# A change to a kernel

A Trainium2 kernel in Tile. Each change is traced through the code before it is run; then its result is given, and at the end why.

## The inputs

From the reference program:

~~~python
D_MODEL = 1024
BATCH = 1
SEQ = 1024
DEPTH = 1
N_MIXERS = 4
N_HEADS = 16
HEAD_DIM = D_MODEL // N_HEADS
BLOCK_Q = 128
CHUNK = 128
GMLP_GROUPS = 8
GMLP_DIM = D_MODEL
LORA_W = 64
LORA_A = 64
LORA_G = 128
N_EXPERTS = 16
N_GROUPS = 4
EXPERTS_PER_GROUP = N_EXPERTS // N_GROUPS
TOP_K = 2
D_EXPERT = 512
ALPHA = (2 * DEPTH) ** 0.25
BETA = (8 * DEPTH) ** -0.25
LN_EPS = 1e-5
GN_EPS = 64e-5
kernel_name = "hybrid_fox_gmlp_stickbreak_rwkv7_grouped_moe"
~~~

The reference program's inputs, by name, type and shape:

~~~text
x: float32 [1, 1024, 1024]
ln1_g: float32 [1, 1024]
ln1_b: float32 [1, 1024]
ln2_g: float32 [1, 1024]
ln2_b: float32 [1, 1024]
fox_w_in: float32 [1, 1024, 4112]
fox_b_f: float32 [1, 16]
fox_w_out: float32 [1, 1024, 1024]
gm_w_in: float32 [0, 1024, 2048]
gm_b_in: float32 [0, 2048]
gm_ln_g: float32 [0, 1024]
gm_ln_b: float32 [0, 1024]
gm_w_s: float32 [0, 8, 128, 128]
gm_b_s: float32 [0, 8, 128]
gm_w_out: float32 [0, 1024, 1024]
sb_w_in: float32 [0, 1024, 3072]
sb_w_out: float32 [0, 1024, 1024]
rw_mu: float32 [0, 6, 1024]
rw_w_rkv: float32 [0, 3, 1024, 1024]
rw_w0: float32 [0, 1024]
rw_w1: float32 [0, 1024, 64]
rw_w2: float32 [0, 64, 1024]
rw_a0: float32 [0, 1024]
rw_a1: float32 [0, 1024, 64]
rw_a2: float32 [0, 64, 1024]
rw_g1: float32 [0, 1024, 128]
rw_g2: float32 [0, 128, 1024]
rw_k_k: float32 [0, 1024]
rw_k_a: float32 [0, 1024]
rw_r_k: float32 [0, 16, 64]
rw_gn_g: float32 [0, 1024]
rw_gn_b: float32 [0, 1024]
rw_w_out: float32 [0, 1024, 1024]
router_w: float32 [1024, 16]
router_b: float32 [16]
moe_w_gate: float32 [1, 16, 1024, 512]
moe_w_up: float32 [1, 16, 1024, 512]
moe_w_down: float32 [1, 16, 512, 1024]
~~~

## The kernel

This version passes the check below. Parts that the changes do not touch are left out, as marked.

~~~python
import math
from contextlib import ExitStack
import numpy as np
import concourse.bass as bass
import concourse.bacc as bacc
import concourse.tile as tile
from concourse import mybir
from concourse.bass_utils import run_bass_kernel_spmd
F32 = mybir.dt.float32
F16 = mybir.dt.float16
BF16 = mybir.dt.bfloat16
I32 = mybir.dt.int32
AF = mybir.ActivationFunctionType
OP = mybir.AluOpType
AX = mybir.AxisListType.X
PSUM = bass.MemoryType.PSUM
DRAM = bass.MemoryType.DRAM
S, D, H, HD = 1024, 1024, 16, 64
NT, KT, NP = S // 128, D // 128, H // 2
E, DE, NG, EG = 16, 512, 4, 4
FT = DE // 128
ALPHA = 2.0 ** 0.25
EPS = 1e-5
WS = 64.0
RWS = 1.0 / WS
PS = 16384.0
VW = 2 * HD + 2
CW = (16.0, 2.0 ** -4, 2.0 ** -12)
BIG = 1e30
CAP = 160
CH = 128
NA, CA, TA = 1, 80, 5
GS = 1024.0
QG = 2
EARLY = ((12, 5), (13, 6))
FETCH = (0,0,1,2,3,5,7,7)
LASTF = 7
NORM = {3:(((0,"vv"),),),4:(((1,"av"),),((2,"av"),),),6:(((4,"av"),),),7:(((3,"vm"),),((5,"av"),),),9:(((7,"ap"),),),11:(((6,"av"),),)}
LASTN = "av,vv".split(",")
ORDER_AT = (5, 7)
PEX = False
NCJ = -(-(S - CAP) // CH)
REG = CAP + NCJ * CH
SLOTS = 2 * S + NA * CA
MAXCH = max(min((SLOTS - k * (CAP + 1)) // CH, k * (NCJ - 1)) + k for k in range(1, E + 1) if k * (CAP + 1) <= SLOTS)
NAMES = ["x", "ln1_g", "ln1_b", "ln2_g", "ln2_b", "fox_w_in", "fox_b_f", "fox_w_out",
         "router_w", "router_b", "moe_w_gate", "moe_w_up", "moe_w_down"]
def dram_ap(t, offset, ap):
    return bass.AP(tensor=t.tensor, offset=t.offset + offset, ap=ap)
class Kern:
    def __init__(self, tc, I, out):
        self.tc, self.nc, self.I, self.out = tc, tc.nc, I, out
        self.fill_q = []
    def split(self, h, l, src, scale, he):
        nc = self.nc
        if he == "act":
            nc.scalar.activation(h, src, AF.Copy, scale=scale)
        else:
            nc.gpsimd.tensor_scalar(h, src, scale, 1.0, op0=OP.mult, op1=OP.mult)
        nc.vector.scalar_tensor_tensor(l, src, scale, h, op0=OP.mult, op1=OP.subtract)
    def tr(self, out, in_):
        n = in_.shape[0]
        self.nc.tensor.transpose(out, in_, self.identf[:n, :n])
    def fill(self, us):
        done = 0
        while us > done and self.fill_q:
            at = next((n for n, u in enumerate(self.fill_q) if len(u) < 3 or u[2] in self.turned[NP - 1]), None)
            if at is None:
                break
            c, f = self.fill_q.pop(at)[:2]
            f()
            done += c
        return done
    def flush(self):
        self.fill(1e9)
    def mm3(self, p, ah, al, bh, bl, first, last):
        nc = self.nc
        nc.tensor.matmul(p, ah, bh, start=first, stop=False)
        nc.tensor.matmul(p, ah, bl, start=False, stop=False)
        return nc.tensor.matmul(p, al, bh, start=False, stop=last)
    def consts(self, pool, tmp):
        nc = self.nc
        jp = tmp.tile([128, 128], I32, name="jp")
        nc.gpsimd.iota(jp, pattern=[[1, 128]], base=0, channel_multiplier=-1)
        self.identf = pool.tile([128, 128], F32, name="identf")
        nc.vector.tensor_scalar(self.identf, jp, 0.0, None, op0=OP.is_equal)
        self.identh = pool.tile([128, 128], F16, name="identh")
        nc.vector.tensor_copy(self.identh, self.identf)
        self.before = pool.tile([128, 128], BF16, name="before")
        nc.vector.tensor_scalar(self.before, jp, 0.0, None, op0=OP.is_gt)
        self.ones = pool.tile([128, 128], BF16, name="ones")
        nc.vector.memset(self.ones, 1.0)
    def front(self, pv, ps):
# ... lines 94 to 97 left out
        def load_x(t):
            xr[t] = pv.tile([128, D], F32, name="xr", bufs=3)
            nc.sync.dma_start(xr[t], x[t * 128:(t + 1) * 128, :])
        wv0, wv1 = ((pv.tile([128, KT, 512], F16, name=f"wvh{i}"), pv.tile([128, KT, 512], F16, name=f"wvl{i}"))
                    for i in range(2))
        def load_wv(half, wv, he):
            for k, m in ((0,1),(1,1),(2,1),(3,1),(4,2),(6,2)) if half == 0 else ((0, 2), (2, 2), (4, 2), (6, 2)):
                r = pv.tile([128, 2, 512], F32, name="wvr", bufs=4)[:, :m, :]
                ks = slice(k, k + m)
                nc.sync.dma_start(r, w_k[:, ks, 2048 + half * 512:2048 + (half + 1) * 512])
                self.split(wv[0][:, ks, :], wv[1][:, ks, :], r, WS, he)
        def transp_x(t):
            ts = slice(t * 128, (t + 1) * 128)
            if t >= 2:
                hl = pv.tile([128, 2, D], F16, name="xhl", bufs=2)
# ... lines 113 to 117 left out
            for c in range(2):
                p = ps.tile([128, 4, 128], F32, name="xp", bufs=2)
# ... lines 120 to 131 left out
        wfr = pv.tile([128, KT, H], F32, name="wfr")
        nc.sync.dma_start(wfr, w_k[:, :, 3072:3072 + H])
        bfb = pv.tile([128, H], F32, name="bfb")
        nc.sync.dma_start(bfb, dram_ap(I["fox_b_f"], 0, [[0, 128], [1, H]]))
        wfh = pv.tile([128, KT, H], F16, name="wfh")
        wfl = pv.tile([128, KT, H], F16, name="wfl")
        self.split(wfh, wfl, wfr, WS, "pool")
        pf = ps.tile([128, NT, H], F32, name="pf")
# ... lines 140 to 159 left out
        def sm(name):
            return pv.tile([128, NT, H], F32, name=name)
# ... lines 162 to 178 left out
        pc = ps.tile([H, 2, 512], F32, name="pc")
        for t in range(NT):
            self.tr(pc[:, t // 4, (t % 4) * 128:(t % 4 + 1) * 128], lf[:, t, :])
        lfT = pv.tile([H, S], F32, name="lfT")
        nc.vector.tensor_copy(lfT, pc.rearrange("p a b -> p (a b)"))
        zeros = pv.tile([H, 1], F32, name="zeros")
        nc.gpsimd.memset(zeros, 0.0)
        cT = pv.tile([H, S], F32, name="cT")
        nc.vector.tensor_tensor_scan(cT, lfT, zeros.to_broadcast([H, S]), 0.0, op0=OP.add, op1=OP.add)
        cp = pv.tile([H, 3, S], F16, name="cp")
        r1, r2 = (pv.tile([H, S], F32, name=f"cr{n}", tag="xr", bufs=3) for n in range(2))
# ... lines 190 to 195 left out
        zt = pv.tile([128, D], F32, name="zt")
        nc.gpsimd.memset(zt, 0.0)
        nc.sync.dma_start(self.acc[S:, :], zt)
    def v_units(self, t, half, wv):
# ... lines 200 to 202 left out
        def unit(k):
            if k == 0:
                st["p"] = self.psj.tile([128, 512], F32, name="pj", bufs=2)
# ... lines 206 to 216 left out
    QKG = [(0, 0), (1, 1024), (2, 3088)]
    def load_w(self, hp, step=None):
        nc = self.nc
        at = 0
        for n, off in self.QKG:
            h = self.wp.tile([128, KT, 128], F16, name="wh", bufs=3)
            l = self.wp.tile([128, KT, 128], F16, name="wl", bufs=3)
            self.W[hp, n] = (h, l)
            for c in range(2):
                def load(n=n, off=off, c=c):
                    r = self.wp.tile([128, 4, 128], F32, name="wr", bufs=3)
                    ks = slice(4 * c, 4 * c + 4)
                    nc.sync.dma_start(r, self.w_k[:, ks, off + hp * 128:off + (hp + 1) * 128])
                    return self.W[hp, n][0][:, ks, :], self.W[hp, n][1][:, ks, :], r
                if step is None:
                    self.split(*load(), WS, "pool")
                else:
                    self.load_split(load, step + (0, 2, 6, 8, 11, 13)[at])
                at += 1
    def load_split(self, load, step):
        def late(tiles):
            with self.tc.issue_after(self.mn.ins), self.tc.issue_after(self.gated.ins):
                self.split(*tiles, WS, "pool")
        self.later.append((step - 4, lambda: self.later.append((step, lambda t=load(): late(t)))))
    def load_c(self, hp):
        for j in range(2):
            o = (1 - j) * 64
            c = self.c_d[2 * hp + j]
            self.nc.sync.dma_start(self.QB[hp % 2][o + 3:o + 6, j, :], c)
            self.nc.sync.dma_start(self.KX[hp % 2][o:o + 3, 2 * j + 1, :], c)
    def bias_rows(self):
        nc, wk = self.nc, self.wk
        w = wk.tile([3, 2, S], F16, name="cw", tag="s", bufs=3)
        for n, sign in enumerate((1.0, -1.0)):
            nc.gpsimd.memset(w[:, n, :], sign * CW[0])
            for m in (1, 2):
                nc.gpsimd.affine_select(w[:, n, :], w[:, n, :], pattern=[[0, S]], compare_op=OP.is_gt,
                                        fill=sign * CW[m], base=m, channel_multiplier=-1)
        self.QB = [wk.tile([128, 2, S], F16, name=f"qb{n}") for n in range(2)]
        self.KX = [wk.tile([128, 4, S], F16, name=f"kx{n}") for n in range(2)]
        for q, k in zip(self.QB, self.KX):
            for j in range(2):
                o = (1 - j) * 64
                nc.gpsimd.memset(q[o:o + 64, j, :], 0.0)
                nc.vector.memset(k[o:o + 64, 2 * j + 1, :], 0.0)
                nc.sync.dma_start(q[o:o + 3, j, :], w[:, 0, :])
                nc.sync.dma_start(k[o + 3:o + 6, 2 * j + 1, :], w[:, 1, :])
        self.identb = wk.tile([128, 128], BF16, name="identb")
        nc.vector.tensor_copy(self.identb, self.identf)
        self.mask = wk.tile([128, 128], BF16, name="mask")
        nc.vector.tensor_scalar(self.mask, self.before, BIG, None, op0=OP.mult)
    def proj_units(self, hp):
        nc, wk = self.nc, self.wk
        st = {}
        def unit(n, c, k):
            h, l = self.W[hp, n]
            cs = slice(c * 512, (c + 1) * 512)
            if k == 0:
                st["p"] = self.psj.tile([128, 512], F32, name="pj", bufs=2)
            p = st["p"]
            if n < 2:
                self.mm3(p, h[:, k, :], l[:, k, :], self.xTh[:, k, cs], self.xTl[:, k, cs],
                         k == 0, k == KT - 1)
            else:
                t = k // 2
                ts = slice(c * 512 + t * 128, c * 512 + (t + 1) * 128)
                for kk in range(k % 2 * 4, k % 2 * 4 + 4):
                    self.mm3(p[:, t * 128:(t + 1) * 128], self.xTh[:, kk, ts], self.xTl[:, kk, ts],
                             h[:, kk, :], l[:, kk, :], kk == 0, kk == KT - 1)
            if k < KT - 1:
                return
            with self.tc.high_priority():
                evac(n, c, p, cs)
        def evac(n, c, p, cs):
            if n == 2:
                sg = self.SG[hp, c] = wk.tile([128, 512], F32, name="sg", bufs=3)
                nc.scalar.activation(sg, p, AF.Tanh, scale=0.5 * RWS)
                nc.gpsimd.tensor_scalar(sg, sg, 0.5, 0.5, op0=OP.mult, op1=OP.add)
                return
            if n == 0 and c == 0:
                self.QA[hp] = wk.tile([128, 2, S], F16, name="qa", bufs=2)
            sc = -RWS * HD ** -0.5 if n == 0 else RWS
            for j in range(2):
                a, o = (slice(h * 64, (h + 1) * 64) for h in (j, 1 - j))
                if n == 0:
                    hi = self.QA[hp][a, j, cs]
                    nc.scalar.activation(hi, p[a], AF.Copy, scale=sc)
                    nc.vector.scalar_tensor_tensor(self.QB[hp % 2][a, j, cs], p[a], sc, hi, op0=OP.mult, op1=OP.subtract)
                    nc.scalar.activation(self.QA[hp][o, j, cs], p[a], AF.Copy, scale=sc)
                else:
                    hi = self.KX[hp % 2][a, 2 * j:2 * j + 2, cs]
                    nc.scalar.activation(hi, p[a, None, :].to_broadcast([64, 2, 512]), AF.Copy, scale=sc)
                    nc.vector.scalar_tensor_tensor(self.KX[hp % 2][o, 2 * j, cs], p[a], sc, hi[:, 0, :], op0=OP.mult,
                                                   op1=OP.subtract)
        return [(0.66, lambda n=n, c=c, k=k: unit(n, c, k)) for n in range(3) for c in range(2)
                for k in range(KT)]
    def attn_s(self, hp, i, j, ps):
        nc, wk = self.nc, self.wk
        n = (i + 1) * 128
        qb = slice(i * 128, (i + 1) * 128)
        sp = ps.tile([128, S], F32, name="sp", bufs=2)
        for c in range((n + 511) // 512):
            ks = slice(512 * c, min(n, 512 * (c + 1)))
            nc.tensor.matmul(sp[:, ks], self.QA[hp][:, j, qb], self.KX[hp % 2][:, 2 * j, ks], start=True, stop=False)
            nc.tensor.matmul(sp[:, ks], self.QB[hp % 2][:, j, qb], self.KX[hp % 2][:, 2 * j + 1, ks], start=False,
                             stop=ks.stop < n)
        nc.tensor.matmul(sp[:, n - 128:n], self.identb, self.mask, start=False, stop=True)
        mn = wk.tile([128, 1], F32, name="mn", bufs=4)
        self.mn = nc.vector.tensor_reduce(mn, sp[:, :n], axis=AX, op=OP.min)
        s = wk.tile([128, S], F32, name="s", bufs=3)
        nc.scalar.activation(s[:, :n], sp[:, :n], AF.Exp, scale=-1.0, bias=mn)
        hl = wk.tile([128, 2 * S], F16, name="hl", bufs=3)[:, :2 * n]
        nc.scalar.activation(hl[:, :n], s[:, :n], AF.Copy, scale=PS)
        nc.vector.scalar_tensor_tensor(hl[:, n:], s[:, :n], PS, hl[:, :n], op0=OP.mult, op1=OP.subtract)
        pT = wk.tile([128, 2 * NT, 128], F16, name="pT", bufs=5)[:, :2 * (i + 1), :]
        nc.sync.dma_start_transpose(pT, hl)
        return pT
    def attn_o(self, hp, i, j, pT, ps):
        nc, wk = self.nc, self.wk
        hd = 2 * hp + j
        nb = QG if hp < NP - 1 else 1
        if i % nb == 0 and j == 0:
            self.o_ps = ps.tile([128, QG, 2, HD + 1], F32, name="ops", bufs=2)
        V = self.V[hd // 8]
        vo = hd % 8 * VW
        vh, vl = slice(vo, vo + HD + 1), slice(vo + HD + 2, vo + VW)
        o = self.o_ps[:, i % nb, j, :]
        for b in range(i + 1):
            nc.tensor.matmul(o, pT[:, b, :], V[b][:, vh], start=(b == 0), stop=False)
            nc.tensor.matmul(o[:, :HD], pT[:, b, :], V[b][:, vl], start=False, stop=False)
            nc.tensor.matmul(o, pT[:, i + 1 + b, :], V[b][:, vh], start=False, stop=(b == i))
        if j == 0 or i % nb < nb - 1:
            return
        T = self.o_ps[:, :nb]
        r = wk.tile([128, QG, 2, 1], F32, name="ro", bufs=2)[:, :nb]
        nc.vector.reciprocal(r, T[:, :, :, HD:])
        x = wk.tile([128, QG, 2, HD], F32, name="ox", bufs=1)[:, :nb]
        nc.vector.tensor_tensor(x, T[:, :, :, :HD], r.to_broadcast([128, nb, 2, HD]), op=OP.mult)
        sg = self.SG[hp, i // 4].rearrange("p (a b c) -> p a b c", b=2, c=HD)[:, (i + 1 - nb) % 4:i % 4 + 1]
        self.gated = nc.gpsimd.tensor_tensor(x, x, sg, op=OP.mult)
        gh, gl = (wk.tile([128, QG, 2, HD], F16, name=f"g{n}", bufs=2)[:, :nb] for n in "hl")
        nc.scalar.activation(gh, x, AF.Copy)
        nc.gpsimd.tensor_tensor(gl, x, gh, op=OP.subtract)
        ts = slice((i + 1 - nb) * 128, (i + 1) * 128)
        def turn():
            for g, oT in ((gh, self.oTh), (gl, self.oTl)):
                nc.sync.dma_start_transpose(oT[:, hp, ts].rearrange("p (a b) -> p a b", b=128),
                                            g.rearrange("p a b c -> p (a b c)"))
            self.turned[hp].add(i)
        self.later.append((self.now + 2, turn))
    def pairs(self, ps):
        LA = 4
        self.bias_rows()
        self.later = []
        todo = [(hp, i, j) for hp in range(NP) for i in ((0,1,6,7,2,3,4,5) if hp < NP - 1 else range(NT)) for j in range(2)]
        per = len(todo) // NP
        self.load_c(0)
        self.fill_q += self.proj_units(0)
        self.load_w(1)
        gates = 2 * KT
        step = (3 * gates * 0.66 + 0.195 * sum(range(1, NT + 1)) * 2) / per
        due = step
        ready = {}
        def start(n):
            if n < len(todo):
                hp = todo[n][0]
                if n % per == 0:
                    while len(self.fill_q) > gates:
                        self.fill(0.1)
                    if hp + 1 < NP:
                        self.load_c(hp + 1)
                        if hp + 2 < NP:
                            self.load_w(hp + 2, n - LA + 11)
                        self.fill_q += self.proj_units(hp + 1)
                ready[n] = self.attn_s(*todo[n], ps)
        for n in range(LA):
            start(n)
        for n, (hp, i, j) in enumerate(todo):
            if n == per * (NP - 1):
                self.flush()
                self.wp_guard.__exit__(None, None, None)
                self.mid_begin()
                for t in range(4):
                    self.fill_q += [u + (t,) if k == KT - 1 else u for k, u in enumerate(self.out_units(t, 0))]
                step, due = 2.3, 0
            start(n + LA)
            if n >= per * (NP - 1):
                due += step - 0.085 * (i + 1) - (0.11 * (todo[n + LA][1] + 1) if n + LA < len(todo) else 0)
                due -= self.fill(due)
            elif n + LA < len(todo):
                due += step - 0.085 * (i + 1) - 0.11 * (todo[n + LA][1] + 1)
                due -= self.fill(due)
            self.now = n
            for at in sorted(self.later, key=lambda t: t[0]):
                if at[0] <= n or n > per * (NP - 1):
                    self.later.remove(at)
                    at[1]()
            self.attn_o(hp, i, j, ready.pop(n), ps)
            if hp in (4, 5) and n % 4 == 0:
                self.load_wo0((n - 4 * per) // 4)
        while self.later:
            self.later.pop(0)[1]()
        self.flush()
    def mid_begin(self):
        tc, nc, I = self.tc, self.nc, self.I
        p2 = self.p2 = self.st.enter_context(tc.tile_pool(name="p2", bufs=1, side="left", reuse_waits="tile"))
        w1 = self.big.tile([128, 2, KT, 512], F16, name="wo1", tag="xTh")
        self.wo[1] = (w1[:, 0], w1[:, 1])
        for k in range(0, KT, 2):
            r = self.wk.tile([128, 2, 512], F32, name="wor", tag="qa", bufs=2)
            nc.sync.dma_start(r, self.wo_k[:, k:k + 2, 512:])
            self.split(w1[:, 0, k:k + 2, :], w1[:, 1, k:k + 2, :], r, WS, "act" if k % 4 else "pool")
        ring = self.big.tile([128, 4, D], F32, name="ring", tag="xTl")
        self.RES = {t: ring[:, t, :] for t in range(4)}
        self.XA = {}
        self.gb = [p2.tile([128, D], F32, name=f"gb{i}") for i in range(2)]
        for t, n in zip(self.gb, ("ln1_g", "ln1_b")):
            nc.sync.dma_start(t, dram_ap(I[n], 0, [[0, 128], [1, D]]))
        self.rw = p2.tile([128, KT, E], F32, name="rw", tag="xh", bufs=2)
        nc.sync.dma_start(self.rw, I["router_w"].rearrange("(k p) e -> p k e", p=128))
        self.rwh, self.rwl = (p2.tile([128, KT, E], F16, name=n) for n in ("rwh", "rwl"))
        self.split(self.rwh, self.rwl, self.rw, WS, "pool")
        self.rb = p2.tile([128, E], F32, name="rb")
        nc.sync.dma_start(self.rb, dram_ap(I["router_b"], 0, [[0, 128], [1, E]]))
        def io(name, n, pattern, base, cm=0, dt=F32):
            t = p2.tile([128, n], dt, name=name)
            nc.gpsimd.iota(t, pattern=pattern, base=base, channel_multiplier=cm,
                           allow_small_or_imprecise_dtypes=True)
            return t
        self.wdesc = io("wdesc", E, [[-1, E]], E)
        self.wasc = io("wasc", E, [[1, E]], 1)
        self.tokid = io("tokid", NT, [[128, NT]], 0, 1, F16)
        self.place = io("place", CAP, [[1, CAP]], 0, 0, F16)
        self.spare = io("spare", 1, [[0, 1]], S, 1)
        self.tg = p2.tile([128, NT, 2, 4], F16, name="tg")
        nc.gpsimd.memset(self.tg[:, :, :, 1], 1.0)
        nc.gpsimd.tensor_copy(self.tg[:, :, :, 0], self.tokid[:, :, None].to_broadcast([128, NT, 2]))
        self.oh = p2.tile([128, NT, 2, E], BF16, name="ohs")
        self.rank = p2.tile([128, NT, 2], F32, name="rank")
        self.asum = None
        self.LA, self.LG, self.idx, self.dst, self.gate, self.HH = {}, {}, {}, {}, {}, {}
    def load_wo0(self, k):
        nc = self.nc
        if k == 0:
            w0 = self.big.tile([128, 2, KT, 512], F16, name="wo0", tag="v0")
            self.wo[0] = (w0[:, 0], w0[:, 1])
        def load():
            r = self.wp.tile([128, 512], F32, name="wr", bufs=3)
            nc.sync.dma_start(r, self.wo_k[:, k, :512])
            return self.wo[0][0][:, k, :], self.wo[0][1][:, k, :], r
        self.load_split(load, self.now + 4)
    def out_units(self, t, c):
# ... lines 469 to 471 left out
        def unit(k):
            if k == 0:
                self.OP[t, c] = self.psj.tile([128, 512], F32, name="pj", bufs=2)
# ... lines 475 to 477 left out
            if k == KT - 1:
                xa = self.p2.tile([128, 512], F32, name="xh", bufs=2)
# ... lines 480 to 491 left out
    def ln(self, res, eps, cut):
        nc, pool, (g, b) = self.nc, self.p2, self.gb
        st = pool.tile([128, 2, 6], F32, name="bst", bufs=2)
        for c in range(2):
            nc.vector.bn_stats(st[:, c, :], res[:, c * 512:(c + 1) * 512])
        mv = pool.tile([128, 2], F32, name="mv", bufs=2)
        nc.vector.bn_aggr(mv, st)
        mean = mv[:, 0:1]
        v, vh, y, a = (pool.tile([128, 1], F32, name=n, bufs=2) for n in ("lv", "lvh", "ly", "la"))
# ... lines 501 to 504 left out
        for _ in range(3):
# ... lines 506 to 509 left out
    def norm1(self, t):
        nc = self.nc
        res = self.RES[t]
        cut = [slice(0, D // 2), slice(D // 2, D)] if t >= 7 else [slice(0, D)]
        self.ln(res, EPS * WS * WS, cut)
        ts = slice(t * 128, (t + 1) * 128)
        hl = self.hl = self.p2.tile([128, 2, D], F16, name="hlr", bufs=1)
        for c in cut:
            nc.scalar.activation(hl[:, 0, c], res[:, c], AF.Copy)
            nc.vector.tensor_tensor(hl[:, 1, c], res[:, c], hl[:, 0, c], op=OP.subtract)
        (nc.scalar if t >= 6 else nc.sync).dma_start(self.hl_d[ts, :], hl.rearrange("p a d -> p (a d)"))
    def logits(self, t, tiles):
        nc, ps = self.nc, self.psr
        if t == tiles[0]:
            self.PR = ps.tile([128, 2 * len(tiles) + 12, E], F32, name="pr", bufs=1)
        hT = self.p2b.tile([128, 2 * KT, 128], F16, name="hT", bufs=1)
# ... lines 526 to 529 left out
        else:
            for c in range(2):
                p = ps.tile([128, 2, KT // 2, 128], F16, name="tp", bufs=2)
# ... lines 533 to 539 left out
    def route(self, tiles):
        nc, p2, ps = self.nc, self.p2b, self.psr
        nt, t0 = len(tiles), tiles[0]
        lg, rk = self.PR[:, :nt], self.PR[:, nt:2 * nt]
        def sm(name, shape=(E,), dt=F32):
            return p2.tile([128, nt] + list(shape), dt, name=name, bufs=1)
        def bt(c):
            return c[:, None, :].to_broadcast([128, nt, c.shape[-1]])
        V = nc.vector
# ... lines 549 to 569 left out
        def v4(a):
            return a.rearrange("p t (a b) -> p t a b", b=EG)
        def f4(a):
            return a.rearrange("p t a b -> p t (a b)")
        def bc(a):
            return a[:, :, :, None].to_broadcast([128, nt, NG, EG])
# ... lines 576 to 591 left out
        ns = self.p2.tile([128, E], F32, name="asums")
        self.asum = self.p2.tile([128, E], BF16, name="asum", bufs=2)
# ... lines 594 to 608 left out
        for q in (0, 1, 2) if prev is None else (2,0,1):
# ... lines 610 to 615 left out
            if prev is None:
                self.LA[q] = p2.tile([128, E], F32, name=f"la{q}")
                V.tensor_copy(self.LA[q][:m, :ne], ll)
            else:
                self.idx[o] = p2.tile([128, E], I32, name=f"idx{q}")
                self.indexed = V.tensor_tensor(self.idx[o][:m, :ne], ll, self.LA[q][:m, :ne], op=OP.add)
        if prev is None:
            self.idxa = p2.tile([128, NA], I32, name="idxa")
# ... lines 624 to 634 left out
        og = p2.tile([128, nt, 2, 3, E], F16, name="og", tag="pd")
# ... lines 636 to 638 left out
        for q in (0, 1, 2) if prev is None else (2,0,1):
# ... lines 640 to 645 left out
            if prev is None:
                self.LG[q] = p2.tile([128, 3, E], F32, name=f"lg{q}")
# ... lines 648 to 653 left out
    def targets(self, key, m, ne, idx, lg):
        nc, p2 = self.nc, self.p2b
        dst = self.dst[key] = p2.tile([128, ne], I32, name=f"dst{key}")
        gate = self.gate[key] = p2.tile([128, ne], F32, name=f"gate{key}")
        e = p2.tile([128, E], F32, name="dste", bufs=2)[:m, :ne]
        nc.vector.tensor_scalar(e, lg[:m, 0, :ne], 0.0, self.spare[:m, :], op0=OP.is_equal, op1=OP.mult)
        nc.vector.tensor_tensor(dst[:m, :], e, idx[:m, :ne], op=OP.add)
        nc.vector.tensor_tensor(gate[:m, :], lg[:m, 1, :ne], lg[:m, 2, :ne], op=OP.add)
        nc.vector.tensor_scalar(gate[:m, :], gate[:m, :], RWS / GS, None, op0=OP.mult)
    def pad(self):
        nc, p2 = self.nc, self.p2
        tot = self.psr.tile([128, E], F32, name="tot", tag="pr", bufs=1)
        nc.tensor.matmul(tot, self.ones, self.asum, start=True, stop=True)
        d, m = (self.p2b.tile([128, NA], F32, name=n) for n in ("padd", "padm"))
        nc.vector.tensor_scalar(d, tot[:, :NA], -1.0, float(CA), op0=OP.mult, op1=OP.add)
        nc.vector.tensor_scalar(m, d, 0.0, self.identf[:, 0:1], op0=OP.max, op1=OP.mult)
        ns = p2.tile([128, E], BF16, name="asum", bufs=2)
        nc.vector.tensor_copy(ns, self.asum)
        nc.vector.tensor_tensor(ns[:, :NA], self.asum[:, :NA], m, op=OP.add)
        self.asum = ns
    def load_chunk(self, n):
# ... lines 675 to 683 left out
        h = pool.tile(shape, F16, name=f"mh{kind}{sfx}")
        l = pool.tile(shape, F16, name=f"ml{kind}{sfx}")
        nk = 1024 // shape[2]
        for c in range(shape[1] // nk):
            if n == 3 * NA:
                if c % 2 == 0:
                    both = self.p3b.tile([128, 2, nk, shape[2]], F32, name="raww", tag=("mh2b", "ml2b")[c // 2])
                r = both[:, c % 2]
            else:
                r = self.p3a.tile([128, nk, shape[2]], F32, name="raw", tag="raw", bufs=5)
# ... lines 694 to 703 left out
    JOBS = [(e, 0, CA) for e in range(NA)] + [(e, CA, CAP - CA) for e in range(NA)] + [(e, 0, CAP) for e in range(NA, E)]
    @staticmethod
    def parts(job):
        e, o, n = job
        return [(o + a, min(128, n - a)) for a in range(0, n, 128)]
    LISTS = [(0, 128, E), (128, CAP - 128, E), (CA, CAP - CA, NA)]
    def gather_first(self, xg):
# ... lines 711 to 713 left out
        xT = self.XT[job] = self.p2b.tile([128, 2 * KT, n], F16, name="xT0")
# ... lines 715 to 717 left out
        for c in range(0, 2 * KT, 8):
            p = self.psr.tile([128, 8, n], F16, name="xq", tag="tp", bufs=2)
# ... lines 720 to 722 left out
    def gather(self, job):
        nc = self.nc
        e, jo, jn = job
        xT = self.p3b.tile([128, 2 * KT, CAP], F16, name="xT", bufs=2)[:, :, :jn]
        for q, (o, n) in enumerate(self.parts(job)):
            xg = self.p3b.tile([128, 2 * D], F16, name=f"xg{q}", bufs=2)
# ... lines 729 to 734 left out
            for c in range(8 if n > 64 and e >= NA else 0, 2 * KT, 8):
                p = self.psr.tile([128, 8, n], F16, name="xq", tag="tp", bufs=2)
# ... lines 737 to 740 left out
    def up_mm(self, gu, job, f):
        e, jo, n = job
        gh, gl = self.MW[3 * e]
        uh, ul = self.MW[3 * e + 1]
        xT = self.XT[job]
        fs = slice(f * 128, (f + 1) * 128)
        for q, (wh, wl) in enumerate(((gh, gl), (uh, ul))):
            for k in range(KT):
                self.mm3(gu[:, q, :], wh[:, k, fs], wl[:, k, fs], xT[:, k, :], xT[:, KT + k, :],
                         k == 0, k == KT - 1)
    def up(self, job, f, ps):
        nc, p3b = self.nc, self.p3b
        e, jo, n = job
        if f == 0:
            self.HH[job] = p3b.tile([128, FT, 2, n], F16, name="hh", bufs=2)
        hh, hl = self.HH[job][:, :, 0, :], self.HH[job][:, :, 1, :]
        fs = slice(f * 128, (f + 1) * 128)
        gu = ps.tile([128, 2, n], F32, name="gu", bufs=3)
        with self.tc.issue_after(self.exp_in.ins) if e < NA and jo == 0 and f >= 2 else ExitStack():
            self.up_mm(gu, job, f)
        t = p3b.tile([128, n], F32, name="t", bufs=2)
        a = p3b.tile([128, n], F32, name="a", bufs=2)
# ... lines 763 to 767 left out
    def down(self, job, ps):
# ... lines 769 to 776 left out
        if big:
            (o, n), = big
            mb = slice(o - jo, o - jo + n)
            p = ps.tile([128, 2, 512], F32, name="yp", bufs=1)
        first = job in self.JOBS[:NA]
        for cc in ((0,), (1,)) if end or first else ((0, 1),):
# ... lines 783 to 791 left out
          if 1:
            if big and 1 in cc:
                if last:
                    self.last_rows(job, o, n, [p[:n, c, :] for c in range(2)])
                else:
                    yr = p3b.tile([128, D], F32, name="yr0", bufs=1)
# ... lines 798 to 806 left out
    def down_small(self, job, o, n):
# ... lines 808 to 813 left out
        yT = self.YT[job] = p3b.tile([128, KT, n], F32, name="yT", bufs=1)
        if n > 32:
            p = self.psr.tile([128, KT, n], F32, name="yp2", tag="pr", bufs=1)
# ... lines 817 to 821 left out
        else:
            p = self.psr.tile([128, KT, 2, n], F32, name="yp2", tag="pr", bufs=1)
# ... lines 824 to 829 left out
            yl = self.p2b.tile([128, KT, n], F32, name="yl", tag="pd", bufs=1)
            nc.scalar.activation(yl, p[:, :, 1, :], AF.Copy)
            nc.vector.tensor_tensor(yT, p[:, :, 0, :], yl, op=OP.add)
    def key(self, job, o):
        return "a" if job in self.JOBS[:NA] else o
    def part_gate(self, job, o, n):
        return self.gate[self.key(job, o)][:n, job[0]:job[0] + 1]
    def add_rows(self, job, o, n, yr):
        self.nc.gpsimd.indirect_dma_start(
            out=self.acc, out_offset=bass.IndirectOffsetOnAxis(ap=self.dst[self.key(job, o)][:n, job[0]:job[0] + 1], axis=0),
            in_=yr[:n, :], in_offset=None, compute_op=OP.add)
    def rows(self, job):
        nc, p3b, ps = self.nc, self.p3b, self.psr
        for o, n in self.parts(job):
# ... lines 844 to 846 left out
            yr = None if job == self.JOBS[-1] else p3b.tile([64, D], F32, name="yr1", bufs=1)
            pq = []
            for c in range(2):
                p = ps.tile([64, 512], F32, name="yq", tag="tp", bufs=2)
# ... lines 851 to 860 left out
    def slots(self):
        nc, p3, ps = self.nc, self.p2, self.psr
        def sm(name, shape, dt=F32):
            return p3.tile([128] + shape, dt, name=name, bufs=1)
        tot = ps.tile([128, E], F32, name="tot", tag="pr", bufs=1)
# ... lines 866 to 875 left out
        exc = p3.tile([128, E, NCJ], F32, name="exc", tag="lim", bufs=1)
        nc.vector.tensor_tensor(exc, inc, val, op=OP.subtract)
        self.exc, self.val, self.inc, self.zero = exc, val, inc, zero
        add = sm("add", [E])
        nc.gpsimd.iota(add, pattern=[[REG, E]], base=0, channel_multiplier=0, allow_small_or_imprecise_dtypes=True)
        pr, su = self.p2b.tile([128, NT * 2, E], F32, name="prd", tag="pd", bufs=1), sm("sum", [NT * 2])
# ... lines 882 to 886 left out
    def chunks(self):
        nc, p2, po = self.nc, self.p2, self.p3b
        self.lst = self.p2b.tile([2, 128], I32, name="lst")
        pid = po.tile([128, 1], F32, name="pid")
        nc.gpsimd.iota(pid, pattern=[[0, 1]], base=0, channel_multiplier=1, allow_small_or_imprecise_dtypes=True)
        fld = po.tile([128, 2, E, NCJ], F32, name="fld")
# ... lines 893 to 896 left out
        eq, dump, lf = po.tile([128, E, NCJ], F32, name="eq"), po.tile([128, E, NCJ], F32, name="edump"), po.tile([128, 2], F32, name="lf")
# ... lines 898 to 901 left out
        pl = self.psr.tile([128, 2, 128], F32, name="pl", tag="tp", bufs=2)
        self.tr(pl[0:2, 0, :], lf)
        nc.vector.tensor_copy(self.lst, pl[0:2, 0, :])
        onesf, diag = po.tile([128, 128], F32, name="onesf"), po.tile([128, 128], F32, name="diag")
# ... lines 906 to 908 left out
        self.vsb = self.p2b.tile([128, 128], F32, name="vsb")
        nc.vector.tensor_copy(self.vsb, pl[:, 1, :])
        self.nch = self.p2b.tile([1, 1], I32, name="nch")
        nc.vector.tensor_copy(self.nch, self.inc[0:1, E - 1, NCJ - 1:NCJ])
    def order(self):
        nc, V, p2, po = self.nc, self.nc.vector, self.p2, self.p3b
        A, q, C = (po.tile([128, NT, E], d, name=n) for n, d in (("ordA", F32), ("ordq", F32), ("ordC", BF16)))
        x, pos = po.tile([128, NT], F32, name="ordx"), po.tile([128, NT], F32, name="ordp")
# ... lines 917 to 920 left out
        rk = self.psr.tile([128, NT + 1, E], F32, name="ordr", tag="tp", bufs=2)
# ... lines 922 to 925 left out
        rks, inc = po.tile([128, NT + 1, E], F32, name="ordt"), po.tile([128, E], F32, name="ordi")
# ... lines 927 to 933 left out
        viol, nz = po.tile([128, 1], F32, name="ordv"), po.tile([128, 1], F32, name="ordn")
# ... lines 935 to 938 left out
        self.again = self.p2b.tile([1, 1], I32, name="again")
        V.tensor_copy(self.again, viol[0:1, :])
        place = self.p2b.tile([128, S], F16, name="places", tag="ohr")
        nc.gpsimd.iota(place, pattern=[[1, S]], base=0, channel_multiplier=0, allow_small_or_imprecise_dtypes=True)
        self.R = []
        for pool, tag in ((p2, "hlr"), (self.p2b, "res"), (self.p2b, "hT")):
            r = pool.tile([128, 2, S], F16, name="ordR", tag=tag)
            self.R += [r[:, 0, :], r[:, 1, :]]
        self.R += [p2.tile([128, S], F16, name="ordR", tag="xh", bufs=2) for _ in range(2)]
        for n in range(NT):
            V.tensor_scalar(self.R[n], place, pos[:, n:n + 1], None, op0=OP.is_equal)
        here, late = po.tile([128, NT], F32, name="ordh"), po.tile([128, NT], F32, name="ordl")
# ... lines 951 to 953 left out
    def perm(self):
        nc, V = self.nc, self.nc.vector
        ll = self.psr.tile([128, NT], F32, name="perm", tag="tp", bufs=2)
        for i in range(NT):
            for n in range(NT):
                nc.tensor.matmul(ll[:, i:i + 1], self.R[n][:, i * 128:(i + 1) * 128], self.tokid[:, n:n + 1],
                                 start=(n == 0), stop=(n == NT - 1))
        self.gidx, self.sidx = (self.p2b.tile([128, NT], I32, name=n) for n in ("gidx", "sidx"))
        V.tensor_copy(self.gidx, ll)
        V.tensor_tensor(self.sidx, self.late, ll, op=OP.add)
    def room(self, i):
        if not self.ROOM:
            for t in (self.p2.tile([128, D], F32, name="fr", tag="hlr"), self.p2b.tile([128, D], F32, name="fr", tag="res"),
                      self.p2b.tile([128, D], F32, name="fr", tag="hT")):
                self.ROOM.append(t)
        if len(self.ROOM) <= i < 5:
            self.ROOM.append(self.p3b.tile([128, D], F32, name="fr", tag="xg0", bufs=2))
        if len(self.ROOM) <= i:
            for tag in ("mh0a", "ml0a", "mh1a", "ml1a"):
                t = self.p3a.tile([128, 2, D], F32, name="fr", tag=tag)
                self.ROOM += [t[:, 0, :], t[:, 1, :]]
        return self.ROOM[i]
    def behind(self):
        st = ExitStack()
        for ins in self.mark:
            st.enter_context(self.tc.issue_after(ins.ins))
        return st
    def fetch(self, idx, n, i):
        r = self.room(i)
        self.nc.gpsimd.indirect_dma_start(out=r[:n, :], out_offset=None, in_=self.acc[:S, :],
                                          in_offset=bass.IndirectOffsetOnAxis(ap=idx, axis=0))
        return r[:n, :]
    def put(self, idx, r):
        put = self.nc.gpsimd.indirect_dma_start(out=self.out, out_offset=bass.IndirectOffsetOnAxis(ap=idx, axis=0),
                                          in_=r, in_offset=None, bounds_check=S - 1, oob_is_err=False)
        self.tc.declare_no_dep(put.ins, group="out", reason="rows of their own")
        self.tc.add_to_no_dep_group("out", put.ins)
    def step(self, k):
        for i in range(NT):
            if FETCH[i] == k:
                self.FR[i] = self.fetch(self.gidx[:, i:i + 1], 128, i)
        if k == LASTF:
            job = self.JOBS[-1]
            self.AG = {o: self.fetch(self.idx[o][:n, job[0]:job[0] + 1], n, NT + q) for q, (o, n) in enumerate(self.parts(job))}
        for group in NORM.get(k, ()):
            with self.behind():
                self.norm2(self.p2b, [(self.FR[i], self.FR[i], on) for i, on in group])
                for i, on in group:
                    self.put(self.sidx[:, i:i + 1], self.FR[i])
    def last_rows(self, job, o, n, ps):
        e = job[0]
        ag, gate = self.AG[o], self.part_gate(job, o, n)
        r = self.LR[o] = self.room(NT + (2 if n > 64 else 3))[:n, :]
        for c in range(2):
            cs = slice(c * 512, (c + 1) * 512)
            self.nc.vector.scalar_tensor_tensor(r[:, cs], ps[c], gate, ag[:, cs], op0=OP.mult, op1=OP.add)
        y = self.p3b.tile([128, D], F32, name="lry", tag="yr0" if n > 64 else "yr1", bufs=1)[:n, :]
        self.norm2(self.p2b, [(r, y, LASTN[n > 64])])
        self.put(self.dst[o][:n, e:e + 1], y)
    def again_all(self):
# ... lines 1014 to 1017 left out
        with tc.For_i(0, k, 1):
# ... lines 1019 to 1023 left out
            with tc.tile_pool(name="py", bufs=1, side="right") as py:
                for t in range(NT):
                    ts = slice(t * 128, (t + 1) * 128)
                    r = py.tile([128, D], F32, name="rr", bufs=3)
# ... lines 1028 to 1030 left out
    def overflow(self, n):
        tc, nc, I, lst = self.tc, self.nc, self.I, self.lst
        with tc.tile_pool(name="po", bufs=1, side="right") as po, \
                tc.tile_pool(name="pso", bufs=1, space=PSUM) as ps:
            with tc.For_i(0, n, 1) as i:
                ev = nc.values_load(lst[1:2, bass.ds(i, 1)], engines=[mybir.EngineType.SP], min_val=0, max_val=E - 1)
                idx, dst = po.tile([128, 1], I32, name="oidx"), po.tile([128, 1], I32, name="odst")
                lg, g, e = po.tile([128, 4], F32, name="olg"), po.tile([128, 1], F32, name="og"), po.tile([128, 1], F32, name="oe")
                vs = po.tile([128, 1], F32, name="ovs")
                nc.sync.dma_start(vs, self.vsb[:, bass.ds(i, 1)])
                off = po.tile([128, NT * 2], F32, name="ooff")
                nc.vector.tensor_scalar(off, self.pos, vs, None, op0=OP.subtract)
                R = po.tile([128, NT * 2, CH], F16, name="oR")
                pi = ps.tile([128, 4], F32, name="oidxp")
# ... lines 1045 to 1054 left out
                for kind, nm in enumerate(("moe_w_gate", "moe_w_up", "moe_w_down")):
                    wt = po.tile([128, FT, D] if kind == 2 else [128, KT, DE], F32, name=f"ow{kind}")
# ... lines 1057 to 1059 left out
                xp = po.tile([128, 2 * D], F16, name="oxp")
                nc.gpsimd.indirect_dma_start(out=xp, out_offset=None, in_=self.hl_d,
                                             in_offset=bass.IndirectOffsetOnAxis(ap=idx[:, 0:1], axis=0))
                xg = po.tile([128, D], F32, name="oxg")
                nc.vector.tensor_tensor(xg, xp[:, :D], xp[:, D:], op=OP.add)
                xT = po.tile([128, KT, 128], F32, name="oxT")
                yT = po.tile([128, KT, 128], F32, name="oyT")
                y = po.tile([128, D], F32, name="oy")
                hT = po.tile([128, FT, 128], F32, name="ohT")
                a = po.tile([128, 128], F32, name="oa")
                def trans(dst, src):
                    for c in range(2):
                        p = ps.tile([128, 4, 128], F32, name="op", bufs=2)
                        for k in range(4):
                            self.tr(p[:, k, :], src(4 * c + k))
                        nc.vector.tensor_copy(dst[:, c * 512:(c + 1) * 512], p.rearrange("p a b -> p (a b)"))
                trans(xT.rearrange("p k t -> p (k t)"), lambda k: xg[:, k * 128:(k + 1) * 128])
                for f in range(FT):
                    gu = ps.tile([128, 2, 128], F32, name="ogu", bufs=2)
# ... lines 1079 to 1085 left out
                for d in range(KT):
                    p = ps.tile([128, 128], F32, name="oyp", bufs=2)
# ... lines 1088 to 1095 left out
    def norm2(self, po, group):
        nc, V, (g, b) = self.nc, self.nc.vector, self.gb
        n, m = len(group), group[0][0].shape[0]
        mv, v, y, a = (po.tile([128, n, k], F32, name=f, bufs=2)[:m] for f, k in (("fmv", 2), ("fv", 1), ("fy", 1), ("fa", 1)))
        gm, bm = g[:m, :], b[:m, :]
        for q, (x, r, (st_on, on)) in enumerate(group):
            if st_on == "a":
                junk = r if r is not x else self.p2.tile([128, D], F16, name="fjunk", tag="xh", bufs=2)[:m, :]
                st = po.tile([128, 8], F32, name="fst", bufs=2)[:m]
# ... lines 1105 to 1112 left out
            else:
                bst = po.tile([128, 2, 6], F32, name="fbst", bufs=2)[:m]
# ... lines 1115 to 1122 left out
        for _ in range(3):
# ... lines 1124 to 1137 left out
    def run(self):
# ... lines 1139 to 1141 left out
        self.turned = [set() for _ in range(NP)]
# ... lines 1143 to 1145 left out
        with ExitStack() as st:
            self.st = st
            dr = st.enter_context(tc.tile_pool(name="dr", bufs=1, space=DRAM))
            self.c_d = dr.tile([H, 3, S], F16, name="c_d")
            self.hl_d = dr.tile([S, 2 * D], F16, name="hl_d")
            self.acc = dr.tile([S + 128, D], F32, name="acc")
            keep = self.keep = st.enter_context(tc.tile_pool(name="keep", bufs=1, side="left"))
            st0 = st.enter_context(ExitStack())
            ot = st0.enter_context(tc.tile_pool(name="ot", bufs=1, side="right"))
            self.oTh = ot.tile([128, KT, S], F16, name="oTh")
            self.oTl = ot.tile([128, KT, S], F16, name="oTl")
            big = self.big = st0.enter_context(tc.tile_pool(name="big", bufs=1, side="right"))
            self.xTh = big.tile([128, KT, S], F16, name="xTh")
            self.xTl = big.tile([128, KT, S], F16, name="xTl")
            v0 = big.tile([128, NT, 8 * VW], F16, name="v0")
            v1 = [big.tile([128, 2, 8 * VW], F16, name=f"v1{c}") for c in range(NT // 2)]
            self.V = [[v0[:, t, :] for t in range(NT)], [v1[t // 2][:, t % 2, :] for t in range(NT)]]
            self.wp_guard = tc.tile_pool(name="wp", bufs=1, side="left")
            self.wp = self.wp_guard.__enter__()
            psj_g = tc.tile_pool(name="psj", bufs=1, space=PSUM, side="right")
            self.psj = psj_g.__enter__()
            with tc.tile_pool(name="pv", bufs=1, side="right") as pv, \
                    tc.tile_pool(name="ps1", bufs=1, space=PSUM) as ps:
# ... lines 1169 to 1171 left out
            with tc.tile_pool(name="wk", bufs=1, side="right", reuse_waits="tile") as self.wk, \
                    tc.tile_pool(name="ps2", bufs=1, space=PSUM, reuse_waits="tile") as ps:
                self.psr = ps
                self.pairs(ps)
            self.p2b = st.enter_context(tc.tile_pool(name="p2b", bufs=1, side="left", reuse_waits="tile"))
            p3a_g = tc.tile_pool(name="p3a", bufs=1, side="left", reuse_waits="tile")
            self.p3a = p3a_g.__enter__()
            with tc.tile_pool(name="ps3", bufs=1, space=PSUM, reuse_waits="tile") as self.psr:
                ring = [self.big.tile([128, D], F32, name=f"ring{c}", tag=f"v1{c}") for c in range(4)]
                for t in range(4, NT):
                    self.RES[t] = ring[t - 4] if t < NT - 1 else self.p2b.tile([128, D], F32, name="res")
# ... lines 1183 to 1194 left out
                p3b_g = tc.tile_pool(name="p3b", bufs=1, side="right", reuse_waits="tile")
                self.p3b = p3b_g.__enter__()
                with tc.tile_pool(name="ps4", bufs=1, space=PSUM, reuse_waits="tile") as ps:
                    jobs = self.JOBS
                    for q, job in enumerate(jobs):
# ... lines 1200 to 1209 left out
                        if q == len(jobs) - 2:
                            for i, n in enumerate(("ln2_g", "ln2_b")):
                                self.gb[i] = self.p2.tile([128, D], F32, name=f"gb{i}")
# ... lines 1213 to 1239 left out
def kernel(**inputs):
    arrays = [np.ascontiguousarray(inputs[n]) for n in NAMES]
    nc = bacc.Bacc("TRN2", target_bir_lowering=False, num_devices=1)
    I = {}
    for n, a in zip(NAMES, arrays):
        I[n] = nc.dram_tensor(f"in_{n}_dram", a.shape, mybir.dt.from_np(a.dtype), kind="ExternalInput").ap()
    out = nc.dram_tensor("out_0_dram", (1, S, D), F32, kind="ExternalOutput").ap()
    with tile.TileContext(nc) as tc:
        Kern(tc, I, out[0]).run()
    res = run_bass_kernel_spmd(nc, [{f"in_{n}_dram": a for n, a in zip(NAMES, arrays)}], core_ids=[0])
    return res.results[0]["out_0_dram"]
~~~

## The check

Each version is built for the chip and then run in the instruction-level simulator with its race detector on. The run must end, and the outputs must be finite and agree with the reference within bounds. A version can fail by a data race, a semaphore race, a deadlock, NaN or inf, wrong values, a read of memory that it has not written, or a refusal by the build. The simulator fills memory that was never written with NaN and refuses most reads of bytes that still belong to an earlier tile. Tile gives a tile its slot at its first write; tiles of one tag take their slots in the order in which the code first writes them, while other ready work may be reordered; a deadlock over slots is found when the kernel is built.

## Change 1, to the kernel above

~~~diff
--- before.py
+++ after.py
@@ -25,6 +25,7 @@
 RWS = 1.0 / WS
 PS = 16384.0
 VW = 2 * HD + 2
+ORDER = [(i, j) for p in ((0, 6), (2, 4)) for q in range(2) for j in range(2) for i in (p[0] + q, p[1] + q)]
 CW = (16.0, 2.0 ** -4, 2.0 ** -12)
 BIG = 1e30
 CAP = 160
@@ -64,7 +65,7 @@
     def fill(self, us):
         done = 0
         while us > done and self.fill_q:
-            at = next((n for n, u in enumerate(self.fill_q) if len(u) < 3 or u[2] in self.turned[NP - 1]), None)
+            at = next((n for n, u in enumerate(self.fill_q) if len(u) < 3 or self.turns[NP - 1].get(u[2], 1e9) <= self.now), None)
             if at is None:
                 break
             c, f = self.fill_q.pop(at)[:2]
@@ -231,11 +232,11 @@
                 if step is None:
                     self.split(*load(), WS, "pool")
                 else:
-                    self.load_split(load, step + (0, 2, 6, 8, 11, 13)[at])
+                    self.load_split(load, step[at])
                 at += 1
     def load_split(self, load, step):
         def late(tiles):
-            with self.tc.issue_after(self.mn.ins), self.tc.issue_after(self.gated.ins):
+            with self.tc.issue_after(self.mn.ins), self.tc.issue_after(self.gated.ins) if self.gated else ExitStack():
                 self.split(*tiles, WS, "pool")
         self.later.append((step - 4, lambda: self.later.append((step, lambda t=load(): late(t)))))
     def load_c(self, hp):
@@ -246,7 +247,7 @@
             self.nc.sync.dma_start(self.KX[hp % 2][o:o + 3, 2 * j + 1, :], c)
     def bias_rows(self):
         nc, wk = self.nc, self.wk
-        w = wk.tile([3, 2, S], F16, name="cw", tag="s", bufs=3)
+        w = wk.tile([3, 2, S], F16, name="cw", tag="s", bufs=2)
         for n, sign in enumerate((1.0, -1.0)):
             nc.gpsimd.memset(w[:, n, :], sign * CW[0])
             for m in (1, 2):
@@ -258,7 +259,7 @@
             for j in range(2):
                 o = (1 - j) * 64
                 nc.gpsimd.memset(q[o:o + 64, j, :], 0.0)
-                nc.vector.memset(k[o:o + 64, 2 * j + 1, :], 0.0)
+                nc.gpsimd.memset(k[o:o + 64, 2 * j + 1, :], 0.0)
                 nc.sync.dma_start(q[o:o + 3, j, :], w[:, 0, :])
                 nc.sync.dma_start(k[o + 3:o + 6, 2 * j + 1, :], w[:, 1, :])
         self.identb = wk.tile([128, 128], BF16, name="identb")
@@ -323,12 +324,12 @@
         nc.tensor.matmul(sp[:, n - 128:n], self.identb, self.mask, start=False, stop=True)
         mn = wk.tile([128, 1], F32, name="mn", bufs=4)
         self.mn = nc.vector.tensor_reduce(mn, sp[:, :n], axis=AX, op=OP.min)
-        s = wk.tile([128, S], F32, name="s", bufs=3)
+        s = wk.tile([128, S], F32, name="s", bufs=2)
         nc.scalar.activation(s[:, :n], sp[:, :n], AF.Exp, scale=-1.0, bias=mn)
         hl = wk.tile([128, 2 * S], F16, name="hl", bufs=3)[:, :2 * n]
         nc.scalar.activation(hl[:, :n], s[:, :n], AF.Copy, scale=PS)
         nc.vector.scalar_tensor_tensor(hl[:, n:], s[:, :n], PS, hl[:, :n], op0=OP.mult, op1=OP.subtract)
-        pT = wk.tile([128, 2 * NT, 128], F16, name="pT", bufs=5)[:, :2 * (i + 1), :]
+        pT = wk.tile([128, 2 * NT, 128], F16, name="pT", bufs=6)[:, :2 * (i + 1), :]
         nc.sync.dma_start_transpose(pT, hl)
         return pT
     def attn_o(self, hp, i, j, pT, ps):
@@ -336,18 +337,18 @@
         hd = 2 * hp + j
         nb = QG if hp < NP - 1 else 1
         if i % nb == 0 and j == 0:
-            self.o_ps = ps.tile([128, QG, 2, HD + 1], F32, name="ops", bufs=2)
+            self.o_ps[i // nb] = ps.tile([128, QG, 2, HD + 1], F32, name="ops", bufs=2)
         V = self.V[hd // 8]
         vo = hd % 8 * VW
         vh, vl = slice(vo, vo + HD + 1), slice(vo + HD + 2, vo + VW)
-        o = self.o_ps[:, i % nb, j, :]
+        o = self.o_ps[i // nb][:, i % nb, j, :]
         for b in range(i + 1):
             nc.tensor.matmul(o, pT[:, b, :], V[b][:, vh], start=(b == 0), stop=False)
             nc.tensor.matmul(o[:, :HD], pT[:, b, :], V[b][:, vl], start=False, stop=False)
             nc.tensor.matmul(o, pT[:, i + 1 + b, :], V[b][:, vh], start=False, stop=(b == i))
         if j == 0 or i % nb < nb - 1:
             return
-        T = self.o_ps[:, :nb]
+        T = self.o_ps[i // nb][:, :nb]
         r = wk.tile([128, QG, 2, 1], F32, name="ro", bufs=2)[:, :nb]
         nc.vector.reciprocal(r, T[:, :, :, HD:])
         x = wk.tile([128, QG, 2, HD], F32, name="ox", bufs=1)[:, :nb]
@@ -362,17 +363,20 @@
             for g, oT in ((gh, self.oTh), (gl, self.oTl)):
                 nc.sync.dma_start_transpose(oT[:, hp, ts].rearrange("p (a b) -> p a b", b=128),
                                             g.rearrange("p a b c -> p (a b c)"))
-            self.turned[hp].add(i)
+            self.turns[hp][i] = self.now + 3
         self.later.append((self.now + 2, turn))
     def pairs(self, ps):
-        LA = 4
+        LA = 5
+        self.gated = None
         self.bias_rows()
         self.later = []
-        todo = [(hp, i, j) for hp in range(NP) for i in ((0,1,6,7,2,3,4,5) if hp < NP - 1 else range(NT)) for j in range(2)]
+        self.o_ps = {}
+        todo = [(hp, i, j) for hp in range(NP) for i, j in
+                (ORDER if hp < NP - 1 else [(i, j) for i in range(NT) for j in range(2)])]
         per = len(todo) // NP
         self.load_c(0)
         self.fill_q += self.proj_units(0)
-        self.load_w(1)
+        self.load_w(1, (1, 2, 5, 6, 10, 11))
         gates = 2 * KT
         step = (3 * gates * 0.66 + 0.195 * sum(range(1, NT + 1)) * 2) / per
         due = step
@@ -386,7 +390,7 @@
                     if hp + 1 < NP:
                         self.load_c(hp + 1)
                         if hp + 2 < NP:
-                            self.load_w(hp + 2, n - LA + 11)
+                            self.load_w(hp + 2, [n - LA + 11 + m for m in (0, 2, 6, 8, 11, 13)])
                         self.fill_q += self.proj_units(hp + 1)
                 ready[n] = self.attn_s(*todo[n], ps)
         for n in range(LA):
@@ -416,6 +420,7 @@
                 self.load_wo0((n - 4 * per) // 4)
         while self.later:
             self.later.pop(0)[1]()
+        self.now += 3
         self.flush()
     def mid_begin(self):
         tc, nc, I = self.tc, self.nc, self.I
@@ -1139,7 +1144,7 @@
         tc, nc, I = self.tc, self.nc, self.I
         self.w_k = I["fox_w_in"].rearrange("a d c -> (a d) c").rearrange("(k p) c -> p k c", p=128)
         self.W, self.QA, self.SG = {}, {}, {}
-        self.turned = [set() for _ in range(NP)]
+        self.turns = [{} for _ in range(NP)]
         self.wo, self.OP = [None, None], {}
         self.wo_k = I["fox_w_out"].rearrange("a (k p) c -> p (a k) c", p=128)
         self.LR, self.FR, self.ROOM, self.YT, self.p2b, self.MW, self.XG, self.XT, self.sp_n = {}, {}, [], {}, None, {}, {}, {}, 0
~~~

### Trace

Step 1. The hunks, in order.
- `ORDER`: a new list of (i, j) pairs.
- `fill`: a three-element unit now waits for `self.turns[NP-1].get(u[2], 1e9) <= self.now`.
- `load_w`: takes a list of steps. `load_split`: `gated` may be None.
- `cw` and `s`: bufs 3 to 2. `pT`: bufs 5 to 6. The KX memset moves from VectorE to GpSimd.
- `o_ps`: becomes a dict keyed by `i // nb`, still tag `ops` with 2 bufs.
- `turn`: records `self.now + 3`.
- `pairs`: `LA = 5`, `gated = None`, a new `todo`, and `self.load_w(1, (1, 2, 5, 6, 10, 11))` in place of an immediate load. The later `load_w` steps become a list.
- The tail adds `self.now += 3`. `run` creates `turns`.

Step 2. `ORDER` expands to i = 0,6,0,6,1,7,1,7,2,4,2,4,3,5,3,5 with j = 0,0,1,1 repeated. That is 16 distinct pairs, so `per` is 128 / 16... corrected: `len(todo) // NP` = 128 // 8 = 16, as before.

Step 3. Do two open `ops` groups collide? Groups 0 and 3 are allocated at indices 0 and 1 and evacuated at indices 6 and 7. Groups 1 and 2 follow at 8 and 9. Two tiles are live against two bufs. Each `attn_o` call opens and closes its accumulation on its own region, and a `first_mm` clears bits and not data, as the Trainium skill states in "PSUM — Partial Sum Buffer". Banks: `sp` 4, `ops` 2, `pj` 2, total 8. Closed. With nb = 1 the key is i and the tile is made at j = 0.

Step 4. SBUF: `s` loses one 1024 × 4 = 4096-byte slot and `pT` gains 16 × 128 × 2 = 4096 bytes. Net zero. The KX memset goes to SBUF, which GpSimd may write.

Step 5. The pacing of `fill`. `step` = (48 × 0.66 + 0.195 × 36 × 2) / 16 = 45.72 / 16 = 2.8575. `start(0)` drains the queue to 16 units, the gates of hp 0, then appends 48 of hp 1. The loop therefore begins with 64 units, whatever stood in the queue before. Let P be the units popped since.
- n = 0: due = 2.8575 + 2.8575 - 0.085 - 0.88 = 4.75, 8 units, P = 8, due -0.53.
- n = 1: +2.0425, 3 units, P = 11.
- n = 2: P = 14. n = 3: P = 17. n = 4: 20. n = 5: 23. n = 6: 26.
- n = 7: due 1.315, 2 units, P = 28. n = 8: 31. n = 9: 34. n = 10: 37, due about -0.07.

Step 6. Are the gates ready? `SG[0,0]` needs P = 8 and is first read at n = 6; `SG[0,1]` needs P = 16 and is first read at n = 7. Both exist by n = 3. The fourth `sg` tile, `SG[1,1]`, needs P = 64. With the forced pops of n = 11, that is n = 15, after the last read of `SG[0,0]` at n = 14. Closed.

Step 7. The `wr` ring with the new steps. Outer entries of `load_w(1)` have keys -3, -2, 1, 2, 6, 7; those of `load_w(2)` have steps 6, 8, 12, 14, 17, 19 and keys 2, 4, 8, 10, 13, 15. At n = 0 loads 1 and 2 are made, at n = 1 load 3 and split 1. At n = 2 loads 4 and 5 precede split 2. Load 5 wants load 2's slot, whose reader is written later. Does that close a cycle? Split 2 needs load 2, an already free `wh` slot and `self.mn` of todo 7, all written before load 5. Nothing it needs follows load 5, so no cycle appears.

Step 8. The `wh` slots. `W[1,0]` is written at n = 1 and 2 and first read when P passes 16, at n = 3. Closed. `W[1,1]` is written at n = 5 and 6 and first read at P = 33, at n = 9. Closed. `W[2,0]` is first written at n = 6 and can take the slot of `W[0,2]`, last read at P = 16. `W[1,2]`, first written at n = 10, can take that of `W[1,0]`, last read at P = 32 (n = 9).

Step 9. Is `W[1,2]` complete before its reader? Its two halves are the steps at `at` = 4 and 5, that is 10 and 11. In the loop body the sequence is `start(n + LA)`, then `due -= self.fill(due)`, then the `for at in sorted(self.later...)` loop. So the half with k = 4..7 is split at n = 11, after the fill of n = 11.
At n = 11, `start(16)` runs because n + LA = 16 and 16 % 16 == 0. `while len(self.fill_q) > gates` pops 27 down to 16, so P = 48. The head of the queue is now hp 1, n = 2, c = 0, k = 0.
Then due = -0.07 + 2.8575 - 0.085 × 5 - 0.11 × 1 = about 2.25, and `fill` pops 4 units: k = 0, 1, 2, 3.

Step 10. Unit k = 1 takes `for kk in range(k % 2 * 4, k % 2 * 4 + 4)`, that is kk = 4..7, and multiplies by `h[:, kk, :]` and `l[:, kk, :]` of `W[1, 2]`. Those columns are first written by the split of step 11, later in the same trip. Tile derives its edges from the order of the code, so no edge makes these matmuls follow that write. The bytes belong to a fresh tile in a slot that held an earlier `wh`/`wl` tile. Unit k = 3 does the same. In the old code `self.load_w(1)` with `step=None` split everything before the loop.

Step 11. Does slack rescue it? Only due ≤ 0.66 at n = 11 would stop before k = 1, and it is about 2.25. An emptier queue would read still earlier. The dependence is on emission order, hence the same on every schedule.

Step 12. The rest. Later loads have margin: `W[2,2]`'s second half is split at n = 19 and read from about n = 27. `turns` is set before `self.now + 3` is compared, and by the tail's flush the last units can pass. The printed lines give `gated` its None case. The bodies of `out_units` and `run` are left out and do not bear on step 10.

Step 13. One fault is found, certain on every schedule: the gate matmuls of hp 1 read the second half of `W[1, 2]` before anything in the code writes it. The `wr` inversion of step 7 is only a remote deadlock candidate. The forecast is a refused read of bytes that were not written for this tile.

Verdict before the run: it reads memory that it has not written, or goes out of bounds (chance of passing: 4 in 100).

### Result

The version read memory that it had not written, or went out of bounds.

~~~text
RuntimeError: Attempt to read data for sbuf tensor wh_1007 (id: 92) accessed memory that's potentially conflicting with
  - wh_1003 (line 223, 
~~~

## Trying a fix

Steps 9 and 10 found this: `wh_1007`, the tensor read, fits `W[1, 2]`; `wh_1003`, with line 223, fits `W[1, 0]`, the slot's earlier owner. The message is cut there. The second half must be split before trip 11's fill; moving its step alone supplies that.

~~~diff
--- before.py
+++ after.py
@@ -377,5 +377,5 @@
         self.load_c(0)
         self.fill_q += self.proj_units(0)
-        self.load_w(1, (1, 2, 5, 6, 10, 11))
+        self.load_w(1, (1, 2, 5, 6, 10, 10))
         gates = 2 * KT
         step = (3 * gates * 0.66 + 0.195 * sum(range(1, NT + 1)) * 2) / per
~~~

Both halves of `W[1, 2]` are split in trip 10, at about 37 pops; its first reader needs pop 49, in trip 11. Its first write stays after the last read of `W[1, 0]` at pop 32. The sixth `wr` load moves to trip 6, ahead of the split that frees its slot in the same trip, but that split needs nothing behind the load. Tile sizes are unchanged. A fault hidden in left-out lines remains the main risk. Chance of passing: 77 in 100.

The patched version passed the check.

The run confirms that splitting the second half in trip 10 ends the unwritten read, and that the sixth load of `load_w(1)`, now ahead of the split that frees its slot, brings no deadlock. By the count of step 7, which takes in the loads of `load_w(2)`, that load is the eighth `wr` load, not the sixth. The patched version was not run on a chip. The patch cures the fault. It keeps the deferred loads and gives up only the one-trip gap between the last two loads and splits.

## Why change 1 failed

The rule that decides comes from the code and the check's stated terms: a reader emitted before the writer gets no edge that makes it wait for that write. Before the change, `self.load_w(1)` took the `step is None` path and split all six halves before the loop, so every reader of those halves followed its writer. A chip would be harmed too: the matmuls would likely use the old q-weights of `W[1, 0]` for the gate (not run).

The trace in hindsight. The forecast was right. Steps 9 and 10 decided it, and step 8 had already given the pair of tiles that share the slot. Step 5 is off in one number: "due 1.315" at n = 7 is 1.3175; the two units and P = 28 stand, since 1.32 covers it. The patched version keeps the order that step 7 doubted, with loads 4 and 5 ahead of split 2, and it passed, so that order is no deadlock there.

To carry over. When a weight load is moved from before a loop to numbered trips inside it, count the queue's pops, forced drains included, and compare the first trip that reads each half with the trip that writes it, minding which comes first within one trip.
